# A change to a kernel

A Trainium2 kernel in Tile. Each change is traced through the code before it is run; then its result is given, and at the end why.

## The inputs

From the reference program:

~~~python
D_MODEL = 2048
BATCH = 1
SEQ = 256
DEPTH = 1
N_META = 16
HEAD_DIM = 64
RWKV_HEADS = 16
RWKV_WIDTH = RWKV_HEADS * HEAD_DIM
FOX_HEADS = 16
FOX_WIDTH = FOX_HEADS * HEAD_DIM
DECAY_LORA = 96
AAA_LORA = 96
GATE_LORA = 256
D_FF = -(-8 * D_MODEL // (3 * 256)) * 256
Q_BLOCK = 128
RMS_EPS = 1e-6
GN_EPS = 64e-5
ATTN_SCALE = HEAD_DIM ** -0.5
RWKV_SPLITS = (RWKV_WIDTH, 2 * RWKV_WIDTH, 3 * RWKV_WIDTH,
               3 * RWKV_WIDTH + DECAY_LORA, 3 * RWKV_WIDTH + DECAY_LORA + AAA_LORA)
RWKV_COLS = 3 * RWKV_WIDTH + DECAY_LORA + AAA_LORA + GATE_LORA
FOX_SPLITS = (FOX_WIDTH, 2 * FOX_WIDTH, 3 * FOX_WIDTH)
FOX_COLS = 3 * FOX_WIDTH + FOX_HEADS
N_IN = RWKV_COLS + FOX_COLS + 2 * D_MODEL
kernel_name = 'hybrid_rwkv7_fox_meta_gated_block'
F32 = jnp.float32
_drawn_inputs = setup_inputs
def setup_inputs(seed: int = 0) -> dict:
    key = jax.random.key(seed)
    ks = jax.random.split(key, 24)
    nrm = lambda k, shape, scale: jax.random.normal(k, shape, F32) * scale
    Dp = DEPTH
    return {
        'x': nrm(ks[0], (BATCH, SEQ, D_MODEL), 1.0),
        'meta_tokens': nrm(ks[1], (N_META, D_MODEL), 1.0),
        'norm1_g': 1.0 + nrm(ks[2], (Dp, D_MODEL), 0.05),
        'w_in': nrm(ks[3], (Dp, D_MODEL, N_IN), D_MODEL ** -0.5),
        'rwkv_mu': jax.random.uniform(ks[4], (Dp, RWKV_COLS), F32, 0.0, 1.0),
        'rwkv_w0': jax.random.uniform(ks[5], (Dp, RWKV_WIDTH), F32, -5.0, -1.0),
        'rwkv_w2': nrm(ks[6], (Dp, DECAY_LORA, RWKV_WIDTH), 0.5 * DECAY_LORA ** -0.5),
        'rwkv_a0': nrm(ks[7], (Dp, RWKV_WIDTH), 0.1),
        'rwkv_a2': nrm(ks[8], (Dp, AAA_LORA, RWKV_WIDTH), 0.5 * AAA_LORA ** -0.5),
        'rwkv_g2': nrm(ks[9], (Dp, GATE_LORA, RWKV_WIDTH), GATE_LORA ** -0.5),
        'rwkv_k_k': 0.85 + nrm(ks[10], (Dp, RWKV_WIDTH), 0.05),
        'rwkv_k_a': 1.0 + nrm(ks[11], (Dp, RWKV_WIDTH), 0.05),
        'rwkv_r_k': nrm(ks[12], (Dp, RWKV_HEADS, HEAD_DIM), 0.1),
        'rwkv_gn_w': 1.0 + nrm(ks[13], (Dp, RWKV_WIDTH), 0.05),
        'rwkv_gn_b': nrm(ks[14], (Dp, RWKV_WIDTH), 0.01),
        'fox_q_norm_g': 1.0 + nrm(ks[15], (Dp, HEAD_DIM), 0.05),
        'fox_k_norm_g': 1.0 + nrm(ks[16], (Dp, HEAD_DIM), 0.05),
        'fox_f_bias': jax.random.uniform(ks[17], (Dp, FOX_HEADS), F32, 1.0, 4.0),
        'w_branch_a': nrm(ks[18], (Dp, RWKV_WIDTH, D_MODEL), RWKV_WIDTH ** -0.5),
        'w_branch_b': nrm(ks[19], (Dp, FOX_WIDTH, D_MODEL), FOX_WIDTH ** -0.5),
        'w_o': nrm(ks[20], (Dp, D_MODEL, D_MODEL), D_MODEL ** -0.5),
        'norm2_g': 1.0 + nrm(ks[21], (Dp, D_MODEL), 0.05),
        'w_gate_up': nrm(ks[22], (Dp, D_MODEL, 2 * D_FF), D_MODEL ** -0.5),
        'w_down': nrm(ks[23], (Dp, D_FF, D_MODEL), D_FF ** -0.5),
    }
def setup_inputs(seed=0):
    import zlib
    import numpy as np
    out = dict(_drawn_inputs(seed))
    spreads = {}
    factors = {'rwkv_w2': 6.449,
     'rwkv_a0': 4.238,
     'rwkv_k_k': 21.54,
     'rwkv_k_a': 3.464,
     'rwkv_gn_w': 3.502,
     'rwkv_gn_b': 28.693,
     'fox_q_norm_g': 7.979,
     'fox_k_norm_g': 5.95}
    for name, (base, spread) in spreads.items():
        noise = np.random.default_rng([zlib.crc32(name.encode()), seed]).standard_normal(out[name].shape)
        drawn = base * np.exp(spread * noise) if base else spread * noise
        out[name] = __import__('jax').numpy.asarray(drawn.astype(out[name].dtype))
    for name, factor in factors.items():
        out[name] = (out[name] * factor).astype(out[name].dtype)
    return out
~~~

## The kernel

This version passes the check below. Parts that the changes do not touch are left out, as marked.

~~~python
import math
from contextlib import ExitStack
import concourse.bass as bass
import concourse.tile as tile
from concourse import mybir
from concourse._compat import with_exitstack
from concourse.masks import make_identity
F32 = mybir.dt.float32
F32R = mybir.dt.float32r
I32 = mybir.dt.int32
AF = mybir.ActivationFunctionType
ALU = mybir.AluOpType
AX = mybir.AxisListType
PSUM = bass.MemoryType.PSUM
DRAM = bass.MemoryType.DRAM
P = 128
D = 2048
NMETA = 16
T = 256
L = NMETA + T
HD = 64
MR = HD + NMETA
W = 1024
DFF = 5632
RMS_EPS = 1e-6
GN_EPS = 64e-5
KAPPA = math.exp(-0.5)
NEG = -1.0e30
R1, R2 = 0.703952253, 2.38924456
ROOT = 0.375 * R1
KT = D // P
C_FOX = 3520
C_FL = 6592
C_GATE = 6608
COLS = {}
NCOL = 0
for _n, _k in (("n1", 16), ("mu", 24), ("mu_w", 1), ("mu_a", 1), ("mu_g", 2), ("w0", 8), ("a0", 8), ("k_k", 8),
               ("k_a", 8), ("r_k", 8), ("gn_w", 8), ("gn_b", 8), ("q_g", 1), ("k_g", 1), ("n2", 16)):
    COLS[_n] = NCOL
    NCOL += _k
NLO = 464
RAWB = 4
WB = 4
ZB = 6
MB = 4
EB = 8
GATEB = 3
PSM = 4
WCOLS = 4 * L
PLACE = (0, 16, 24)
APART = (1, 32, 32)
PLACE_T = (8, 16)
SHIFT = 96
LANES = 108
BETWEEN = 2
MIX = 0.47
FAST = list(range(4, 14))
SLOW = [i for i in range(22) if i not in FAST]
ORDER = [SLOW[:4] + [i for pair in zip(FAST, SLOW[4:] + FAST[-1:]) for i in pair],
         SLOW[:1] + [i for pair in zip(FAST, SLOW[1:]) for i in pair] + SLOW[11:]]
# ... lines 61 to 67 stand in the diff
HOP = 3050
SPREAD = 12000
PREP = 5200
LANE = 24000
GAP = 250
HOLD = 3500
LERP = 2800
BIAS = 30000
STEP = 1000
NORM = 6500
SUMS = 3500
X_V = 1900
X_SC = 1600
X_EXP = 1100
X_DIV = 2600
X_PT = 2000
X_PT0 = 4400
Y_SQ = 1400
N_SUM = 2000
N_FIRST = 1800
N_ROOT = 3600
Y_KK = 2900
Y_DECAY = 1400
Y_AB = 6000
Y_MAT = 2900
Y_NEXT = 5200
Y_BONUS = 1200
Y_TRBK = 1400
Y_TRV = 1100
Y_TR0 = 1600
Y_RHS = 1400
Y_U = 1400
Y_XT = 1400
Y_QT = 1200
Y_GN = 1400
FORGET = 14000
SCALES = 2500
@with_exitstack
def hybrid_block(ctx, tc, A, out, dbg=None):
    nc = tc.nc
    dbg = dbg or {}
    x = A["x"][0]
    w_in = A["w_in"][0]
    def dump(name, ap):
        if name in dbg:
            nc.sync.dma_start(dbg[name], ap)
    cp = ctx.enter_context(tc.tile_pool(name="cp", bufs=1))
    wp = ctx.enter_context(tc.tile_pool(name="wp", bufs=1))
    psm = ctx.enter_context(tc.tile_pool(name="psm", bufs=PSM, space=PSUM))
    psa = ctx.enter_context(tc.tile_pool(name="psa", bufs=8 - PSM, space=PSUM))
    dp = ctx.enter_context(tc.tile_pool(name="dp", bufs=1, space=DRAM))
    def main_ps(name):
        return psm.tile([P, 512], F32, tag="main", name=name)
    def aux_ps(name):
        return psa.tile([P, 512], F32, tag="aux", name=name)
    ident = cp.tile([P, P], F32, tag="ident", name="ident")
    make_identity(nc, ident)
    bones = cp.tile([P, P], F32R, tag="bones", name="bones")
    bsum = cp.tile([P, 2], F32, tag="bsum", name="bsum")
    nc.gpsimd.memset(bsum, 0.0)
    mup = cp.tile([P, P], F32, tag="mup", name="mup")
    cmask = cp.tile([P, P], F32, tag="cmask", name="cmask")
    nc.gpsimd.memset(cmask, 0.0)
    nc.gpsimd.affine_select(out=cmask, in_=cmask, compare_op=ALU.is_ge, fill=NEG, base=0,
                            pattern=[[-1, P]], channel_multiplier=1)
    for h in range(2):
        rows = slice(h * HD, (h + 1) * HD)
        nc.gpsimd.memset(bsum[rows, h:h + 1], 1.0)
        nc.gpsimd.memset(mup[rows, :], 1.0)
        for i, op in enumerate((ALU.is_gt, ALU.is_ge)):
            v = mup[rows, i * HD:(i + 1) * HD]
# ... lines 139 to 197 left out
    raw0 = wp.tile([P, 1024], F32, tag="raw", name="raw", bufs=RAWB)
# ... lines 199 to 209 left out
    def xsplit(i, m):
        k = 2 * i + m
        src, sc = (xs[i][:, m, :], vc("n1", k)) if k > 0 else (x0[:, :L], x0[:, L:])
        nc.scalar.activation(xh[:, k, :], src, AF.Copy, scale=sc)
        nc.vector.scalar_tensor_tensor(xl[:, k, :], src, sc, xh[:, k, :].bitcast(F32),
                                       op0=ALU.mult, op1=ALU.subtract)
    def squares(i):
        if i == 0:
            for m, src in enumerate((x0[:, :L], xs[0][:, 1, :])):
                nc.scalar.activation(xsum[:, m, :], src, AF.Square)
            return
        nc.scalar.activation(xs[i], xs[i], AF.Square)
        nc.vector.tensor_tensor(xsum, xsum, xs[i], op=ALU.add)
    def rsqrt_steps(pool, y, x, shape, tag):
        t = shape if pool is None else pool.tile(shape, F32, tag=tag, name=tag)
        nc.vector.tensor_scalar(y.bitcast(I32), x.bitcast(I32), -0.5, 1595932665.0, op0=ALU.mult, op1=ALU.add)
        nc.vector.tensor_tensor(t, y, y, op=ALU.mult)
        nc.vector.scalar_tensor_tensor(t, x, -1.0, t, op0=ALU.mult, op1=ALU.mult)
        nc.vector.scalar_tensor_tensor(y, t, R2, y, op0=ALU.add, op1=ALU.mult)
# ... lines 229 to 231 left out
        nc.vector.scalar_tensor_tensor(t, t, 10.0 / 3.0, t, op0=ALU.add, op1=ALU.mult)
        nc.vector.tensor_scalar(t, t, ROOT, 5.0 * ROOT, op0=ALU.mult, op1=ALU.add)
# ... lines 234 to 238 left out
    def rstd1():
        parts = [et(f"{n}1").bitcast(F32R) for n in ("xqh", "xql")]
        split(*parts, xsum)
        def back():
# ... lines 243 to 246 left out
            nc.vector.tensor_scalar(ms, ps, 1.0 / D, RMS_EPS, op0=ALU.mult, op1=ALU.add)
# ... lines 248 to 258 left out
    def wload(parts, n, between=None, lay=None):
        raw = wp.tile([P, 1024], F32, tag="raw", name="raw", bufs=RAWB)
        wh = wp.tile([P, WCOLS], F32R, tag="wh", name="wh", bufs=WB)
        wl = wp.tile([P, WCOLS], F32R, tag="wl", name="wl", bufs=WB)
        if lay is not None:
            (_, _, shape, ((_, src),)), = parts
            odd, *first = lay
            nc.sync.dma_start(raw.rearrange("p (k c) -> p k c", c=shape[1]), src)
            if odd is None:
                rr = raw.rearrange("p (r c) -> p r c", c=T)
                th, tl = (t.rearrange("p (r c) -> p r c", c=L)[:, :, s:s + T] for t, s in zip((wh, wl), first))
            else:
                rr = raw.rearrange("p (j q c) -> p q j c", q=2, c=shape[1])
                th, tl = ((t if odd else t[:, s:s + 1024]).rearrange("p (q e) -> p q e", q=2)
                          [:, :, odd and s:(odd and s) + 512].rearrange("p q (j c) -> p q j c", c=shape[1])
                          for t, s in zip((wh, wl), first))
            nc.scalar.activation(th, rr, AF.Copy)
            nc.vector.tensor_tensor(tl, rr, th.bitcast(F32), op=ALU.subtract)
            return [(th, tl)]
        res = []
        for prow, c0, shape, srcs in parts:
# ... lines 280 to 283 left out
            kw = {f"d{i}": d for i, d in enumerate(shape)}
            def v(t):
                return t[:prow, c0:c0 + size].rearrange(f"p ({names}) -> p {names}", **kw)
            for sel, src in srcs:
                nc.sync.dma_start(v(raw)[sel], src)
# ... lines 289 to 291 left out
            nc.scalar.activation(wh[:prow, cs_], raw[:prow, cs_], AF.Copy)
            nc.vector.tensor_tensor(wl[:prow, cs_], raw[:prow, cs_], wh[:prow, cs_].bitcast(F32), op=ALU.subtract)
# ... lines 294 to 296 left out
    def kblock(ap):
        return ap.rearrange("(k p) c -> p k c", p=P)
    def mm3(ps, wh, wl, ah, al, first, last):
        nc.tensor.matmul(ps, wh, ah, start=first, stop=False)
        nc.tensor.matmul(ps, wh, al, start=False, stop=False)
# ... lines 302 to 346 left out
    def run(jobs):
        for load, mul in jobs:
# ... lines 349 to 361 left out
    def halves(dst, ps):
        nc.scalar.activation(dst, ps[:, :T], AF.Copy)
        nc.vector.tensor_tensor(dst, dst, ps[:, T:], op=ALU.add)
    def cm_jobs(wap, nk, act, n0, n, post, alloc=main_ps, name="cm", two=True, lay=PLACE):
# ... lines 366 to 368 left out
        def mk(q):
            def load():
                return wload([(P, 0, [kb, cols], [((ALL,), kblock(wap[q * kb * P:(q + 1) * kb * P, :]))])], 1024,
# ... lines 372 to 391 left out
    def lerp(ps, rows, mucol, dst, full, later=None):
# ... lines 393 to 401 left out
        if later is None:
            nc.vector.tensor_tensor(d[:rows, :n], pr, cu, op=ALU.subtract)
        else:
            nc.gpsimd.tensor_tensor(d[:rows, :n], pr, cu, op=ALU.subtract)
        def finish():
            nc.vector.scalar_tensor_tensor(dst, d[:rows, :n], mucol, cu, op0=ALU.mult, op1=ALU.add)
# ... lines 408 to 415 left out
    def split(hi, lo_, src):
        nc.scalar.activation(hi, src, AF.Copy)
        nc.vector.tensor_tensor(lo_, src, hi.bitcast(F32), op=ALU.subtract)
# ... lines 419 to 430 left out
    def lora_jobs():
        box = []
        def mk(q):
            def load():
                raw = raw0 if q == 0 else wp.tile([P, 1024], F32, tag="raw", name="raw", bufs=RAWB)
                wh = wp.tile([P, WCOLS], F32R, tag="wh", name="wh", bufs=WB)
                wl = wp.tile([P, WCOLS], F32R, tag="wl", name="wl", bufs=WB)
                if q > 0:
                    nc.sync.dma_start(raw[:, :2 * NLO], A["lora"][q])
                if 0 < q < 7:
                    xload(q + 1)
                for k in range(2):
                    cs = slice(k * NLO, (k + 1) * NLO)
                    if q == 0 and k == 0:
                        nc.vector.tensor_copy(wh[:, cs], raw[:, cs])
                    xsplit(q, k)
                    if q > 0 or k > 0:
                        nc.scalar.activation(wh[:, cs], raw[:, cs], AF.Copy)
                    nc.vector.tensor_tensor(wl[:, cs], raw[:, cs], wh[:, cs].bitcast(F32), op=ALU.subtract)
# ... lines 450 to 453 left out
            def mul(w):
# ... lines 455 to 459 left out
                for k in range(2):
                    kt = q * 2 + k
                    if q == 0:
                        for i, (w_, x_) in enumerate(((wh, xh), (wh, xl), (wl, xh))):
                            for ps, c0, m, n0, n in outs:
                                nc.tensor.matmul(ps[:m, :n], w_[:, k, c0:c0 + m], x_[:, kt, n0:n0 + n],
# ... lines 466 to 472 left out
                if q == 7:
                    for i, rows in enumerate((96, 112)):
# ... lines 475 to 486 left out
    def lora_post(pw, pa, pg0, pg1):
# ... lines 488 to 490 left out
        split(twh, twl, tw[:96, :L])
        ad = zt_("ad")
        lerp(pa, 96, vc("mu_a")[:96], ad[:96, :L], True)
        split(adh, adl, ad[:96, :L])
        nc.vector.tensor_tensor(fl[flr, :], pa[flr, :L], rsb[flr], op=ALU.mult)
        nc.vector.tensor_scalar(fl[flr, :], fl[flr, :], vc("mu_a")[flr], None, op0=ALU.add)
        for i, pg in enumerate((pg0, pg1)):
# ... lines 498 to 500 left out
            split(sgh[:, i, :], sgl[:, i, :], sg[:, :T])
    def forget_gate():
# ... lines 503 to 507 left out
        nc.vector.scalar_tensor_tensor(fa[flr, :L], fl[flr, :], 0.0, fa[flr, :L], op0=ALU.min, op1=ALU.subtract)
        nc.vector.tensor_tensor_scan(fc[flr, :], ones[flr, 0:1].to_broadcast([16, L]),
                                     fa[flr, :L], 0.0, op0=ALU.mult, op1=ALU.add)
# ... lines 511 to 531 left out
    def head_sums(dst, sqs, name):
# ... lines 533 to 537 left out
        return [(dst[:, 4 * i:4 * i + 4], ps[:, 4 * i:4 * i + 4]) for i in range(2)]
    def head_norms(xs, root, dst, floor, name):
        parts = []
        for m in range(2):
            hi, lo_ = (zt_(f"{n}{name}{m}")[:, :L].bitcast(F32R) for n in ("nh", "nl"))
            split(hi, lo_, xs[m])
# ... lines 544 to 546 left out
        for m in range(2):
            ps = aux_ps(f"{name}{m}")[:, :L]
            for i, part in enumerate(parts[m]):
# ... lines 550 to 563 left out
        for m in range(2):
            nc.vector.tensor_tensor(xs[m], xs[m], zs[m], op=ALU.mult)
            nc.vector.scalar_tensor_tensor(ys[m], xs[m], -3.0, ys[m], op0=ALU.add, op1=ALU.mult)
            nc.vector.scalar_tensor_tensor(dst[:, m, :], ys[m], -0.5, dst[:, m, :], op0=ALU.mult, op1=ALU.mult)
    def rwkv_jobs(g):
# ... lines 569 to 572 left out
        jobs = []
        def post(nm, off, full):
            def f(pss):
                for m in range(2):
                    mc = vc("mu", off // P + g * 2 + m)
                    dst = box[nm]
                    lerp(pss[m], P, mc, dst[:, m, :] if full else dst[:, m, :T], full, box["done"])
            return f
        for nm, off, full in (("k", 1024, True), ("v", 2048, True), ("r", 0, False)):
            n0, n = (0, L) if full else (14, T + 2)
            jobs += cm_jobs(w_in[:, off + c0:off + c0 + 256], KT, xhl, n0, n, post(nm, off, full), name=f"{nm}{g}", lay=APART)
        def load():
            cs_ = slice(c0, c0 + 256)
            return wload([(96, 0, [2, 256], [((ALL, 0), A["rwkv_w2"][0][:, cs_]), ((ALL, 1), A["rwkv_a2"][0][:, cs_])]),
                          (P, 512, [2, 256], [((ALL,), kblock(A["rwkv_g2"][0][:, cs_]))])], 1024)
        def mul(w):
# ... lines 589 to 597 left out
            with tc.manual_schedule(engines={nc.scalar.engine}):
                for m in range(2):
                    nc.scalar.activation(gg[:, m, :], pgs[m], AF.Copy)
                for nm, i, dh, dl, bname in (("sig", 0, twh, twl, "w0"), ("aa", 1, adh, adl, "a0")):
                    dst = box[nm] = et(f"{nm}{g}")
                    for m in range(2):
# ... lines 604 to 606 left out
                        nc.scalar.activation(dst[:, m, :], ps, AF.Sigmoid, bias=vc(bname, 2 * g + m))
                nc.scalar.preload_act_table_set("natural_log_exp_and_others")
            spawn(rwkv_bg(g, box), HOP)
        jobs.append((load, mul))
        return jobs
    def hb(h):
# ... lines 613 to 615 left out
    def bcast(ap, n):
        return ap.unsqueeze(1).to_broadcast([P, n, ap.shape[1]])
    def rwkv_bg(g, box):
# ... lines 619 to 625 left out
        for m in range(2):
            nc.vector.tensor_scalar(kf[:, m, :], ag[:, m, :], 1.0, vi("k_a", m), op0=ALU.subtract, op1=ALU.mult)
        nc.vector.scalar_tensor_tensor(kf, kf, 1.0, kr, op0=ALU.add, op1=ALU.mult)
# ... lines 629 to 636 left out
        yield from head_norms([sq[:, m, :] for m in range(2)], root, kk,
                              lambda x_, ps: nc.vector.tensor_scalar(x_, ps, 1e-24, None, op0=ALU.max), f"ss{g}")
        yield Y_KK
        cs = et(f"cs{g}")
        for m in range(2):
            nc.vector.tensor_tensor_scan(cs[:, m, :], scanm, sg_[:, m, :], 0.0, op0=ALU.mult, op1=ALU.add)
        dd = et(f"dd{g}")
        ex = sg_
        nc.vector.tensor_tensor(ex, cs, sg_, op=ALU.subtract)
# ... lines 646 to 656 left out
        def scaled(i, src):
            body = lambda t: t[:, :, NMETA:].rearrange("p m (c t) -> p m c t", t=HD)
            nc.vector.tensor_tensor(bk[:, :, :, i, :], body(src), body(di), op=ALU.mult)
            nc.vector.tensor_tensor(bk0[:, :, i, 0:NMETA], src[:, :, 0:NMETA], di[:, :, 0:NMETA], op=ALU.mult)
# ... lines 661 to 670 left out
        split(*parts, sq[:, :, :T])
# ... lines 672 to 675 left out
        for m in range(2):
            pss = [aux_ps(f"mat{g}{m}{h}") for h in range(2)]
            for c in range(4):
                for h in range(2):
                    pe_mm(pss[h][:, c * P:(c + 1) * P], bk[hb(h), m, c].rearrange("p x t -> p (x t)"),
                                     ar[hb(h), :, m, tok(c)], start=True, stop=True)
            for h in range(2):
                nc.vector.tensor_tensor(NK[:, h, 4 * m:4 * m + 4, :], pss[h].rearrange("p (c w) -> p c w", w=P),
                                        bcast(mup, 4), op=ALU.mult)
# ... lines 685 to 687 left out
        for m in range(2):
            for h in range(2):
                pe_mm(pss[h][:MR, m * NMETA:(m + 1) * NMETA], bk0[hb(h), m].rearrange("p x t -> p (x t)")[:, :MR],
                      ar[hb(h), 0, m, 0:NMETA], start=True, stop=True)
# ... lines 692 to 710 left out
        for h in range(2):
            for m in range(2):
                nc.gpsimd.tensor_copy(NK[0:HD, h, 4 * m:4 * m + 4, 0:HD],
                                      ar[hb(h), 0, m, NMETA:].rearrange("p (c t) -> p c t", t=HD))
        yield Y_NEXT
        bo = ot(f"bo{g}")
        for m in range(2):
            ps = aux_ps(f"bs{g}{m}")[:, :T]
            for i, part in enumerate(parts):
# ... lines 720 to 722 left out
            nc.gpsimd.tensor_scalar(bo[:, m, :], bo[:, m, :], vi("gn_b", m), None, op0=ALU.add)
# ... lines 724 to 740 left out
        for cc in range(2):
            nc.scalar.activation(SV[HD:, :, cc::2, :].rearrange("p h i d -> p i h d"),
                                 ps[hb(cc), :].rearrange("p (i h d) -> p i h d", h=2, d=HD), AF.Copy)
# ... lines 744 to 759 left out
        for s_ in range(31):
# ... lines 761 to 764 left out
            nc.vector.tensor_tensor(xv, xv, tv, op=ALU.add)
# ... lines 766 to 777 left out
        def step(c, S, BK, SV, NK, X, Y):
# ... lines 779 to 784 left out
            for m, h in mh:
                pe_mm(ps[hb(h), m * HD:(m + 1) * HD], NK[:, h, ii(m), 0:HD], SV[:, h, ii(m), :],
# ... lines 787 to 791 left out
            for m, h in mh:
                pe_mm(ps[hb(h), m * HD:(m + 1) * HD], X[hb(h), ii(m), :], R[hb(h), m, :],
                                 start=True, stop=True)
            if not first:
                psy = aux_ps(f"y{g}{c}")
                for m, h in mh:
                    pe_mm(psy[hb(h), m * HD:(m + 1) * HD], ar[hb(h), 1, m, tok(c)], S0[hb(h), m, :],
# ... lines 799 to 802 left out
            if not last:
                ps = aux_ps(f"s{g}{c}")
                for m, h in mh:
                    pe_mm(ps[hb(h), m * HD:(m + 1) * HD], BK[:, h, ii(m), :], SV[:, h, ii(m), :],
                                     start=True, stop=True)
            if not first:
                for m, h in mh:
                    pe_mm(psy[hb(h), m * HD:(m + 1) * HD], NK[:, h, ii(m), HD:], SV[:, h, ii(m), :],
                          start=False, stop=True, skip=True)
            if not last:
                S2 = st_(f"S{g}{c}")
                dcb = dc[:, :, c + 1:c + 2].to_broadcast([P, 2, HD])
                src = pv2(ps)
                if not first:
                    Sa = st_(f"Sa{g}{c}")
                    nc.vector.tensor_tensor(Sa, src, S0, op=ALU.add)
                    src = Sa
                for h in range(2):
                    nc.vector.tensor_tensor(SVm[0:HD, h, c + 1:c + 6:4, :], src[hb(h)], dcb[hb(h)], op=ALU.mult)
                nc.vector.tensor_tensor(S2, src, dcb, op=ALU.mult)
# ... lines 823 to 855 left out
        nc.vector.tensor_reduce(s1, Y, axis=AX.X, op=ALU.add)
        nc.vector.tensor_scalar(s1, s1, 1.0 / HD, None, op0=ALU.mult)
        nc.vector.tensor_tensor(Y, Y, s1.unsqueeze(2).to_broadcast([P, 8, HD]), op=ALU.subtract)
# ... lines 859 to 861 left out
        nc.vector.tensor_reduce(s2, ysq, axis=AX.X, op=ALU.add)
        nc.vector.tensor_scalar(s1, s2, 1.0 / HD, GN_EPS, op0=ALU.mult, op1=ALU.add)
# ... lines 864 to 870 left out
        for cc in range(2):
            for h in range(2):
                dst = yg[hb(h)].rearrange("p m (e f t) -> p m e f t", f=2, t=HD)[:, :, :, cc, :]
                src = ps[hb(cc), :].rearrange("p (m e h t) -> p m e h t", m=2, e=2, h=2)[:, :, :, h, :]
                if h == cc:
                    nc.scalar.activation(dst, src, AF.Copy)
                else:
                    nc.vector.tensor_copy(dst, src)
        for m in range(2):
            nc.vector.scalar_tensor_tensor(yg[:, m, :], yg[:, m, :], vi("gn_w", m), bo[:, m, :],
                                           op0=ALU.mult, op1=ALU.add)
# ... lines 882 to 890 left out
    def fox_jobs(g):
# ... lines 892 to 895 left out
        jobs = []
# ... lines 897 to 901 left out
        def q_norms(sqs):
            for i, (d, ps) in enumerate(head_sums(hs, sqs, f"fss{g}")):
                nc.vector.tensor_scalar(d, ps, 1.0 / HD, eps1[:, i:i + 1], op0=ALU.mult, op1=ALU.add)
# ... lines 905 to 907 left out
        def k_norms(sqs):
# ... lines 909 to 911 left out
            yield from head_norms(sqs, root, kn,
                                  lambda x_, ps: nc.vector.scalar_tensor_tensor(
                                      x_, ps, 1.0 / HD, epsw, op0=ALU.mult, op1=ALU.add), f"fk{g}")
            ready.append(1)
        def post(dst, n):
            def f(pss):
                sqs = []
                for m in range(2):
                    ps = pss[m]
                    if dst is vv:
                        nc.scalar.activation(dst[:, m, :], ps[:, :n], AF.Copy)
                        continue
                    sq = sqf(m)
                    if dst is qn:
                        halves(dst[:, m, :], ps)
                        nc.scalar.activation(sq[:, :n], dst[:, m, :], AF.Square)
                    else:
                        nc.scalar.activation(sq, ps[:, :n], AF.Square)
                        nc.scalar.activation(dst[:, m, :], ps[:, :n], AF.Copy, scale=qk8)
                    sqs.append(sq)
                if dst is vv:
                    spawn(fox_bg(g, qn, kn, vv, hs, hr, ready), HOP)
                else:
                    spawn((q_norms if dst is qn else k_norms)(sqs), SUMS)
            return f
        for off, dst, n0, n in ((0, qn, NMETA, T), (1024, kn, 0, L), (2048, vv, 0, L)):
            jobs += cm_jobs(w_in[:, off + c0:off + c0 + 256], KT, xhl, n0, n, post(dst, n), name=f"f{off}{g}",
                            lay=PLACE if dst is qn else APART)
        return jobs
    def fox_bg(g, qn, kn, vv, hs, hr, ready):
# ... lines 942 to 959 left out
        def biases(m):
# ... lines 961 to 964 left out
            for h in range(2):
                for t, b_ in enumerate((b1[:, h, :], bias[:, h, :])):
                    nc.gpsimd.tensor_scalar(b_, bias[:, h, :NMETA + (t + 1) * P], cq[:, t, h0 + h:h0 + h + 1],
                                            hs[:, qc(t, m, h)], op0=ALU.add, op1=ALU.mult)
            nc.gpsimd.tensor_tensor(b1[:, :, d0], b1[:, :, d0], cmb, op=ALU.add)
            nc.gpsimd.tensor_tensor(bias[:, :, d1], bias[:, :, d1], cmb, op=ALU.add)
            return b1, bias
        nq = [NMETA + P, L]
        def scores(m, b1, bias):
# ... lines 974 to 976 left out
            for t in range(2):
                for h in range(2):
                    pe_mm(pss[h][:, cq_[t]], qn[hb(h), m, t * P:(t + 1) * P], kn[hb(h), m, :nq[t]],
                          start=True, stop=True)
            for t in range(2):
                n = nq[t]
                for h in range(2):
# ... lines 984 to 986 left out
                    nc.vector.tensor_tensor_reduce(s[:, :n], pss[h][:, cq_[t]], bb, 1.0, -3.0e38, op0=ALU.add,
# ... lines 988 to 996 left out
        for m in range(2):
# ... lines 998 to 1018 left out
            for i in range(3):
                for h in range(2):
                    vs = slice(m * P + h * HD, m * P + (h + 1) * HD)
                    o = po[hb(h), :T]
# ... lines 1023 to 1036 left out
    todo = [(j, b) for j in range(8) for b in range(2)]
# ... lines 1038 to 1044 left out
    def gate_jobs():
        j, b = todo.pop(0)
        def post(pss):
            for m in range(2):
                if gt is None:
# ... lines 1050 to 1052 left out
                    spilled.add((j, b))
# ... lines 1054 to 1062 left out
    while len(todo) > 1:
# ... lines 1064 to 1079 left out
    def split_group(g):
        for dst, src in ((yas, ya), (ybs, yb)):
            gs = slice(2 * g, 2 * g + 2)
            split(dst[:, gs, 0, NMETA:], dst[:, gs, 1, NMETA:], src[:, gs])
    def branch_jobs(j):
# ... lines 1085 to 1088 left out
        jobs = []
        def post(b):
            def f(pss):
                if b == 0:
                    tf = tl.rearrange("p b m t -> p (b m) t")
                    nc.vector.tensor_tensor(tf, tf, bcast(rsb[:, NMETA:], 4), op=ALU.mult)
# ... lines 1095 to 1097 left out
                if b == 1:
                    nc.vector.tensor_tensor(tl[:, 0], tl[:, 0], tl[:, 1], op=ALU.add)
                    split(mgh[:, 2 * j:2 * j + 2, :], mgl[:, 2 * j:2 * j + 2, :], tl[:, 0])
            return f
        for b, (wn, act) in enumerate((("w_branch_a", yas), ("w_branch_b", ybs))):
            jobs += cm_jobs(A[wn][0][:, j * 256:(j + 1) * 256], 8, act, NMETA, T, post(b),
                            alloc=aux_ps, name=f"br{b}{j}", two=False, lay=APART)
        return jobs
    ahead = gate_jobs()
    for g, job in enumerate(ahead):
        run([job])
# ... lines 1109 to 1130 left out
    def sums_of_tokens(sr, name, u0, u1, turned):
        (a11, a21), (a12, a22) = ((u[:, :P], u[:, P:]) for u in (u0, u1))
        sx = sr[:, 1].bitcast(F32)
        if turned:
            for n, x_, y_ in ((0, a21, a22), (1, sx[:, 0], a11)):
                nc.vector.scalar_tensor_tensor(sx[:, n], x_, -1.0, y_, op0=ALU.mult, op1=ALU.subtract)
        else:
            for n, x_, y_, op in ((0, a21, a22, ALU.add), (1, sx[:, 0], a11, ALU.subtract)):
                nc.vector.tensor_tensor(sx[:, n], x_, y_, op=op)
        for n, x_, y_ in ((2, a11, a21), (3, a12, sx[:, 1])):
            nc.vector.tensor_tensor(sx[:, n], x_, y_, op=ALU.subtract)
        yield LATER
        split(sr[:, 0], sr[:, 1], sx)
        d = dp.tile([P, 2, 4, P], F32, tag=name, name=name)
        nc.gpsimd.dma_start(d, sr.bitcast(F32))
        return d
    hsd = []
    def tm_jobs(wap, nk, ah, al, post, name, lay=PLACE_T):
        box = []
        def mk(q):
            def load():
                return wload([(P, 0, [2, 512], [((ALL,), kblock(wap[q * 256:(q + 1) * 256, :]))])], 1024,
                             lay=(None, *lay))
            def mul(w):
# ... lines 1155 to 1157 left out
                end = q == nk // 2 - 1
                for k, t in ((0, 0), (1, 0), (0, 1), (1, 1)):
# ... lines 1160 to 1167 left out
                    if end and k == 1:
# ... lines 1169 to 1171 left out
    for j in range(4):
        js = slice(j * 512, (j + 1) * 512)
        nc.sync.dma_start(hh[:, :, js], x[:, js].rearrange("(t p) c -> p t c", p=P))
        def post(t, ps, j=j, js=js):
            nc.vector.tensor_tensor(hh[:, t, js], ps, hh[:, t, js], op=ALU.add)
# ... lines 1177 to 1182 left out
            for k in range(4 * j, 4 * j + 4):
# ... lines 1184 to 1188 left out
                split(hts[:, k, 0, NMETA:], hts[:, k, 1, NMETA:], tmp)
                tmps.append(tmp)
                if k % 2:
                    sr = wo.tile([P, 2, 4, P], F32R, tag="hs", name=f"hs{k // 2}r", bufs=2)
                    sums = sums_of_tokens(sr, f"hs{k // 2}", *tmps[-2:], True)
                    try:
                        while True:
                            next(sums)
                    except StopIteration as e:
                        hsd.append(e.value)
        run(tm_jobs(A["w_o"][0][:, js], KT, mgh, mgl, post, f"wo{j}"))
    finish_job()
    nc.vector.tensor_reduce(rs2, ss2, axis=AX.X, op=ALU.add)
    ms2 = hp.tile([P, 2], F32, tag="ms2", name="ms2")
    nc.vector.tensor_scalar(ms2, rs2, 1.0 / D, RMS_EPS, op0=ALU.mult, op1=ALU.add)
    rsqrt_small(hp, rs2, ms2, [P, 2], "rst2")
    wo_pool.__exit__(None, None, None)
    mg_pool.__exit__(None, None, None)
    ys_pool.__exit__(None, None, None)
    y_pool.__exit__(None, None, None)
    ap_pool = tc.tile_pool(name="ap", bufs=1, side="right", reuse_waits="tile")
    acp = ap_pool.__enter__()
    NF = DFF // P
    act = {}
    def room(half, j, name, dtype=F32):
        return acp.tile([P, 4, T], dtype, tag=f"{half}{j}", name=name)
    def act_of(j):
        if j not in act:
            act[j] = [room(half, j, f"ac{half}{j}", F32R) for half in "hl"]
        return act[j]
    wgu = A["w_gate_up"][0]
    ssd = {}
    gu_pool = tc.tile_pool(name="gu", bufs=1, reuse_waits="tile")
    gu = gu_pool.__enter__()
    obs = gu.tile([P, 2, P], F32, tag="bu", name="ob")
    for tag, n, dtype, bufs in (("bv", 256, F32, 1), ("fh", 784, F32R, 1), ("fl", 784, F32R, 1), ("ub", 1024, F32, 1),
                                ("hb", 1024, F32, 1), ("fr", 1024, F32, 2)):
        gu.tile([P, n], dtype, tag=tag, name=f"{tag}0", bufs=bufs)
    for t in range(2):
        nc.vector.tensor_copy(obs[:, t], rs2[:, t:t + 1].to_broadcast([P, P]))
    def spread():
        prb = aux_ps("prb")[:, :T]
        for t in range(2):
            pe_tr(prb[:, t * P:(t + 1) * P], obs[:, t], ident)
        nc.vector.tensor_copy(rsb2, prb)
        return
        yield
    spawn(spread(), SPREAD)
    def home(t):
        return t.rearrange("p (a n c) -> p a n c", a=2, n=4)
    homes = [home(gu.tile([P, 1024], F32R, tag=f"home{i}", name=f"home{i}")) for i in (2, 3, 0, 1)]
    homes = homes[2:] + homes[:2]
    for j in PLAIN[-2:]:
        homes += [home(room(half, j, f"home{half}{j}", F32R).rearrange("p m c -> p (m c)")) for half in "hl"]
    def gates_of(j):
        return room(*(("l", BLOCK[-1]) if j == PLAIN[-2] else ("h", j)), f"gates{j}")
    def plain_jobs(j):
        gs = []
        rb = bcast(rsb2, 4)
        def post_gate(pss):
            g = gates_of(j)
            gs.append(g)
            for m in range(4):
                halves(g[:, m], pss[m])
            def rest():
                nc.vector.tensor_tensor(g, g, rb, op=ALU.mult)
                yield LATER
                nc.scalar.activation(g, g, AF.Silu)
            spawn(rest(), LATER)
        def post_up(pss):
            ub = gu.tile([P, 4, T], F32, tag="ub", name=f"ub{j}")
            for m in range(4):
                halves(ub[:, m], pss[m])
            def rest():
                nc.vector.tensor_tensor(ub, ub, gs[0], op=ALU.mult)
                yield LATER
# ... lines 1265 to 1276 stand in the diff
        return (cm_jobs(wgu[:, j * 512:(j + 1) * 512], KT, hts, NMETA, T, post_gate, name=f"gt{j}")
                + cm_jobs(wgu[:, DFF + j * 512:DFF + (j + 1) * 512], KT, hts, NMETA, T, post_up, alloc=aux_ps if j == PLAIN[-1] else main_ps, name=f"up{j}"))
    def token(i, k, t):
        at = NMETA + t * P
        return tuple(hts[:, 2 * i + k, a, at:at + P] for a in range(2))
    def block_jobs(j):
        gbs = []
        def group(col, post, name):
            box = []
            def mk(i):
                src = wgu[i * 256:(i + 1) * 256, col + j * 512:col + (j + 1) * 512]
                first, end = i == 0, i == KT // 2 - 1
                raws = []
# ... lines 1290 to 1301 stand in the diff
                    w = [wp.tile([P, WCOLS], F32R, tag=t, name=t, bufs=WB)[:, c:c + 1024]
                         for t, c in zip(("wh", "wl"), PLACE_T)]
                    split(*w, raws[0])
                    return w
                def product(at, a, w, n, opens=False, closes=False):
                    o = box[0][at]
                    hi, lo_ = (x_[:, n * 256:(n + 1) * 256] for x_ in w)
                    nc.tensor.matmul(o, a[0], hi, start=first and opens, stop=False, skip_group_check=True)
                    nc.tensor.matmul(o, a[1], hi, start=False, stop=False, skip_group_check=True)
                    nc.tensor.matmul(o, a[0], lo_, start=False, stop=end and closes, skip_group_check=True)
                    slot(3 * 256 / 2.4)
                def s_of(n):
                    return tuple(homes[i][:, a, n, :] for a in range(2))
                def mul0(w):
                    if first:
                        b = [aux_ps(f"{name}{n}") for n in range(4)]
# ... lines 1318 to 1330 stand in the diff
            return [mk(i) for i in range(KT // 2)]
# ... lines 1332 to 1338 stand in the diff
                nc.vector.tensor_tensor(o, a, b, op=ALU.add)
        def post_gate(ps):
            gb = gates_of(j).rearrange("p (t m) c -> p t (m c)", t=2)
            gbs.append(gb)
            sums(gb, ps, f"bg{j}")
            def rest():
                for t in range(2):
                    nc.scalar.activation(gb[:, t], gb[:, t], AF.Silu, scale=rs2[:, t:t + 1])
                return
                yield
            spawn(rest(), 2 * LATER)
        def post_up(ps):
            hb = gu.tile([P, 2, 512], F32, tag="hb", name=f"hb{j}")
            sums(hb, ps, f"bh{j}")
            def turn():
                nc.vector.tensor_tensor(hb, hb, gbs[0], op=ALU.mult)
                yield FOLD
                pts = [aux_ps(f"bt{j}{b}") for b in range(2)]
                for b, pt in enumerate(pts):
                    for m in range(2):
                        for t in range(2):
                            c = (2 * b + m) * P
                            pe_tr(pt[:, m * T + t * P:m * T + (t + 1) * P], hb[:, t, c:c + P], ident)
                yield LATER
                for b, pt in enumerate(pts):
                    split(*(t[:, 2 * b:2 * b + 2] for t in act_of(j)), pt.rearrange("p (m t) -> p m t", m=2))
            spawn(turn(), LATER)
        return [group(0, post_gate, f"bg{j}"), group(DFF, post_up, f"bh{j}")]
    def nudge(w):
        lo_ = w[0][1]
        while len(lo_.shape) > 2:
            lo_ = lo_[:, 0]
        nc.gpsimd.tensor_copy(hp.tile([P, 1], F32, tag="nudge", name="nudge"), lo_[:, 0:1].bitcast(F32))
    firm = tc.manual_schedule(engines={e.engine for e in (nc.tensor, nc.vector, nc.scalar, nc.gpsimd, nc.sync)})
    firm.__enter__()
# ... lines 1374 to 1383 stand in the diff
        w = load()
        queue.append((mul, w))
        if len(queue) > AHEAD:
            mul, v = queue.pop(0)
            mul(v)
# ... lines 1389 to 1395 stand in the diff
    drain()
    firm.__exit__(None, None, None)
    wdn = A["w_down"][0]
    fast = FAST
    def tokens(i, k, t):
        return [a[:, 2 * (i % 2) + k, t * P:(t + 1) * P] for a in act_of(i // 2)]
    finish_job()
    gu_pool.__exit__(None, None, None)
    ht_pool.__exit__(None, None, None)
    dn_pool = tc.tile_pool(name="dnp", bufs=1, reuse_waits="tile")
    dn = dn_pool.__enter__()
    sst = dn.tile([P, len(fast), 2, 3, P], F32R, tag="sst", name="sst")
    hh = dn.tile([P, 2, D], F32, tag="hh", name="hh2")
    def sums_of(i):
        nc.gpsimd.dma_start(sst[:, fast.index(i)], ssd[i][:, :, :3])
        for a, t in enumerate(tokens(i, 0, 1)):
            nc.gpsimd.dma_start(t, ssd[i][:, a, 3])
    def a_of(i, k, t):
        return tokens(i, k, t)
    def s_of(i, n):
        return a_of(i, 0, 1) if n == 3 else tuple(sst[:, fast.index(i), a, n, :] for a in range(2))
    def rows(ap):
        return ap.rearrange("p (r c) -> p r c", c=T)
    def product(ps, a, w, half, first, last):
        o = ps.rearrange("p (a c) -> p a c", a=2)
        hi, lo_ = (x_[:, 2 * half:2 * half + 2] for x_ in w)
        nc.tensor.matmul(o, a[0], hi, start=first, stop=False)
        nc.tensor.matmul(o, a[1], hi, start=False, stop=False)
        nc.tensor.matmul(o, a[0], lo_, start=False, stop=last)
        slot(3 * 512 / 2.4)
    def split_tiles():
        return [wp.tile([P, WCOLS], F32R, tag=t, name=t, bufs=WB).rearrange("p (r c) -> p r c", c=L)[:, :, s:s + T]
                for t, s in zip(("wh", "wl"), PLACE_T)]
    def slow_jobs(i, cg, cs, end):
        def mk(x_):
            def load():
                j = 2 * cg + x_
                return wload([(P, 0, [2, 512], [((ALL,), kblock(wdn[i * 256:(i + 1) * 256, j * 512:(j + 1) * 512]))])],
                             1024, lay=(None, *PLACE_T))
            def mul(w):
                if not cs:
                    cs.extend(main_ps(f"dn{cg}{n}") for n in range(4))
                first = i == ORDER[cg][0]
                for t in range(2):
                    for k in range(2):
                        product(cs[2 * t + x_], a_of(i, k, t), w[0], k, first and k == 0, end and k == 1)
                    if end:
                        post(cg, t, x_, cs[2 * t + x_])
            return load, mul
        return [mk(0), mk(1)]
    def fetch(i, cg):
        q = dn.tile([P, 2, 1024], F32, tag="q", name=f"q{cg}{i}", bufs=2)
        for k in range(2):
            nc.sync.dma_start(q[:, k, :], wdn[i * 256 + k * P:i * 256 + (k + 1) * P, cg * 1024:(cg + 1) * 1024])
        return q
    def fast_jobs(i, cg, q, cs, ps, end):
        ts = []
        def tile_of():
            ts.append(dn.tile([P, 2, 512], F32, tag="tt", name="tt", bufs=2))
            return ts[-1]
        def half_split(src, n=4):
            w = split_tiles()
            split(*(t[:, :n] for t in w), rows(src)[:, :n])
            return w
        def load0():
            w = half_split(q[:, 0], 2)
            nc.vector.tensor_tensor(tile_of(), q[:, :, 512:], q[:, 0].rearrange("p (x c) -> p x c", x=2),
                                    op=ALU.subtract)
            return w
        def load1():
            w = half_split(q[:, 1])
            t = tile_of()
            nc.vector.tensor_tensor(t[:, 0], q[:, 1, 512:], ts[0][:, 0], op=ALU.subtract)
            nc.vector.tensor_tensor(t[:, 1], q[:, 1, :512], t[:, 0], op=ALU.subtract)
# ... lines 1470 to 1475 left out
        def mul0(w):
            if not ps:
                ps.extend(aux_ps(f"dnp{cg}{n}") for n in range(4))
            product(ps[0], a_of(i, 0, 0), w, 0, first, end)
        def mul1(w):
            product(cs[1], s_of(i, 3), w, 1, False, False)
            product(cs[0], a_of(i, 1, 0), w, 0, False, False)
        def mul2(w):
            product(ps[1], s_of(i, 0), w, 0, first, end)
            product(ps[3], s_of(i, 2), w, 1, first, end)
        def mul3(w):
            product(ps[2], s_of(i, 1), w, 0, first, end)
            product(cs[2], a_of(i, 1, 1), w, 1, False, False)
            if end:
                sums_of_products(cg, ps)
        return [(load0, mul0), (load1, mul1), (load2, mul2), (load3, mul3)]
    def scaled(t, o, x_):
        nc.vector.scalar_tensor_tensor(o, x_, rs2[:, t:t + 1], o, op0=ALU.mult, op1=ALU.add)
    def sums_of_products(cg, ps):
        p1, p5, p6, p7 = ps
        h11, h12, h21, h22 = (hh[:, t, (2 * cg + x_) * 512:(2 * cg + x_ + 1) * 512] for t in range(2) for x_ in range(2))
        u = dn.tile([P, 512], F32, tag="u", name=f"u{cg}", bufs=1)
        nc.scalar.activation(u, p1, AF.Copy)
        nc.vector.tensor_tensor(u, p6, u, op=ALU.add)
        for o, x_ in ((h11, p1), (h12, p5), (h12, u)):
            scaled(0, o, x_)
        nc.vector.tensor_tensor(u, p7, u, op=ALU.add)
        for o, x_ in ((h22, p5), (h21, u), (h22, u)):
            scaled(1, o, x_)
    def post(cg, t, x_, ps):
        j = 2 * cg + x_
# ... lines 1507 to 1529 left out
    for cg in range(2):
        cs, ps = [], []
        for i in ORDER[cg]:
            if i in QUICK[cg]:
                at = quads.index((i, cg)) + 1
                if at < len(quads):
                    got[quads[at]] = fetch(*quads[at])
# ... lines 1537 to 1598 left out
~~~

## The check

Each version is built for the chip and then run in the instruction-level simulator with its race detector on. The run must end, and the outputs must be finite and agree with the reference within bounds. A version can fail by a data race, a semaphore race, a deadlock, NaN or inf, wrong values, a read of memory that it has not written, or a refusal by the build. The simulator fills memory that was never written with NaN and refuses most reads of bytes that still belong to an earlier tile. Tile gives a tile its slot at its first write; tiles of one tag take their slots in the order in which the code first writes them, while other ready work may be reordered; a deadlock over slots is found when the kernel is built. The race detector takes semaphore waits and drains, with what follows from them, as order. Queue order serves between TensorE's matmuls and transposes, except in the row-tile case below; on another engine it does not order a compute instruction's write after an earlier compute instruction's read, whatever the distance. It also counts as data races, when nothing orders them, two engines on one PSUM bank and 32-partition quadrant, reads included; two matmuls from different row tiles of one tiling mode into one bank and quadrant; and two Pool instructions in which different Q7 cores both read or both write the same 16 partitions, the cores being counted from each operand's start partition. A wait on an engine's compute instruction covers its earlier compute instructions. Most reads of SBUF or PSUM bytes last written under another tensor's name are refused, padding included.

## Change 1, to the kernel above

~~~diff
--- before.py
+++ after.py
@@ -61,7 +61,8 @@
 QUICK = [FAST[:-1], FAST]
 PLAIN = list(range(8))
 BLOCK = list(range(8, 11))
-STARTS = (6, 23, 42, 59, 78, 95)
+SPANS = ((8, 26, (11, 17, 21)), (28, 43, ()), (45, 62, (51, 59)), (64, 80, (75,)), (82, 99, (85, 93)),
+         (101, 116, ()))
 FOLD = 6000
 AHEAD = 3
 LATER = 2500
@@ -1265,12 +1266,9 @@
                 split(*act_of(j), ub)
                 for i in range(2):
                     if 2 * j + i in FAST:
-                        yield LATER
+                        yield (i + 1) * LATER
                         shape = "p (a n c) -> p a n c"
-                        if i == 0 and j < PLAIN[-2]:
-                            sr = room("l", BLOCK[-1], f"ss{2 * j + i}r", F32R).rearrange("p m c -> p (m c)")
-                        else:
-                            sr = gu.tile([P, 1024], F32R, tag="hb", name=f"ss{2 * j + i}r")
+                        sr = room("l", BLOCK[-1], f"ss{2 * j + i}r", F32R).rearrange("p m c -> p (m c)")
                         ssd[2 * j + i] = yield from sums_of_tokens(sr.rearrange(shape, a=2, n=4), f"ss{2 * j + i}",
                                                                    ub[:, 2 * i], ub[:, 2 * i + 1], False)
             spawn(rest(), LATER)
@@ -1290,12 +1288,14 @@
                 def load0():
                     raw = gu.tile([P, 1024], F32, tag="fr", name="fr", bufs=2)
                     raws.append(raw)
-                    nc.sync.dma_start(raw.rearrange("p (k c) -> p k c", c=512), kblock(src))
+                    rn = raw.rearrange("p (n c) -> p n c", c=256)
+                    for k, to in enumerate((rn[:, 0::3], rn[:, 1:3])):
+                        nc.sync.dma_start(to, src[k * P:(k + 1) * P, :].rearrange("p (x c) -> p x c", x=2))
                     w = [gu.tile([P, 784], F32R, tag=t, name=t)[:, c:c + 768] for t, c in zip(("fh", "fl"), PLACE_T)]
-                    split(*w, raw[:, 256:])
-                    b12, b11, b22, b21 = (raw[:, n * 256:(n + 1) * 256] for n in range(4))
-                    for o, x_, y_, op in ((b11, b11, b12, ALU.subtract), (b12, b22, b12, ALU.subtract),
-                                          (b22, b22, b11, ALU.add), (b21, b21, b22, ALU.subtract)):
+                    split(*w, raw[:, :768])
+                    b11, b21, b22, b12 = (raw[:, n * 256:(n + 1) * 256] for n in range(4))
+                    nc.vector.tensor_tensor(rn[:, 0::3], rn[:, 0::2], bcast(b12, 2), op=ALU.subtract)
+                    for o, x_, y_, op in ((b22, b22, b11, ALU.add), (b21, b21, b22, ALU.subtract)):
                         nc.vector.tensor_tensor(o, x_, y_, op=op)
                     return w
                 def load1():
@@ -1318,13 +1318,13 @@
                         box.append({n: b[c // 2][:, (c % 2) * 256:(c % 2 + 1) * 256]
                                     for c, n in enumerate(("p1", "c12", "c11", None, "p7", "p5", "p6", "c21"))})
                     product("p1", token(i, 0, 0), w, 0, True)
-                    product("c12", s_of(3), w, 1, False, True)
-                    product("c11", token(i, 1, 0), w, 2, True, True)
+                    product("c12", s_of(3), w, 2, False, True)
+                    product("c11", token(i, 1, 0), w, 1, True, True)
                 def mul1(w):
-                    product("p7", s_of(2), w, 0, True)
-                    product("p5", s_of(0), w, 1, False, True)
+                    product("p7", s_of(2), w, 3, True)
+                    product("p5", s_of(0), w, 0, False, True)
                     product("p6", s_of(1), w, 2, True)
-                    product("c21", token(i, 1, 1), w, 3, False, True)
+                    product("c21", token(i, 1, 1), w, 1, False, True)
                     if end:
                         post(box[0])
                 return [(load0, mul0), (load1, mul1)]
@@ -1332,7 +1332,7 @@
         def sums(dst, ps, name):
             u, v = (gu.tile([P, 256], F32, tag=n, name=f"{name}{n}") for n in ("bu", "bv"))
             def at(t, x_):
-                return dst[:, t, 256 * (1 - x_):256 * (2 - x_)]
+                return dst[:, t, 256 * x_:256 * (x_ + 1)]
             nc.scalar.activation(u, ps["p1"], AF.Copy)
             for o, a, b in ((at(0, 0), ps["c11"], u), (u, ps["p6"], u), (v, ps["p5"], u), (at(0, 1), ps["c12"], v),
                             (u, ps["p7"], u), (at(1, 0), ps["c21"], u), (at(1, 1), ps["p5"], u)):
@@ -1374,10 +1374,11 @@
     plain = [job for j in PLAIN for job in plain_jobs(j)]
     groups = [g for j in BLOCK for g in block_jobs(j)]
     todo, at = [], 0
-    for n, g in zip(STARTS, groups):
-        for i, job in enumerate(job for block in g for job in block):
-            todo += plain[at:n + i] + [job]
-            at = n + i
+    for (n, end, spare), g in zip(SPANS, groups):
+        jobs = [job for block in g for job in block]
+        for p, job in zip([p for p in range(n, end + 1) if p not in spare], jobs):
+            todo += plain[at:p] + [job]
+            at = p
     todo += plain[at:]
     queue, loads = [], list(zip(homes, hsd))
     for n, (load, mul) in enumerate(todo):
@@ -1389,7 +1390,7 @@
         if loads and isinstance(w[0], tuple):
             if n > 1:
                 nudge(w)
-            if n % 2 or n == 0 or n > STARTS[0]:
+            if n % 2 or n == 0 or n > SPANS[0][0]:
                 nc.gpsimd.dma_start(*loads.pop(0))
     for mul, v in queue:
         mul(v)
~~~

### Trace

1. Hunks in the diff's order.
 - `STARTS` becomes `SPANS` with six entries; it moves block jobs among plain jobs.
 - `rest` in `plain_jobs`: the pause becomes `(i + 1) * LATER`, and `sr` always takes tag `l10` (one slot) instead of sometimes tag `hb`.
 - `load0`: two DMAs into `raw` through `rn`, slot order b11, b21, b22, b12; the split covers `raw[:, :768]`; one strided subtract replaces two.
 - `mul0` and `mul1`: the weight index `n` is renumbered.
 - `sums.at`: the column halves are no longer swapped.
 - The `todo` loop, and the threshold for home loads (6 becomes 8).

2. Are there exactly 16 places per group? A group has KT//2 = 8 blocks of 2 jobs. The spans give 19-3, 16, 18-2, 17-1, 18-2 and 16, all 16, so `zip` drops nothing. The plain jobs number 8 x 2 x 8 = 128, and 116 is below that. In the first group `todo` is plain[0:8], job, plain[8:9], job, and so on.

3. Does the new layout hold the right blocks? `rn[:, 0::3]` is slots 0 and 3 and receives rows k=0, x=0 and 1: b11 and b12. `rn[:, 1:3]` receives k=1: b21 and b22. The names `b11, b21, b22, b12` match. Each DMA has 128 partitions, and together they write all 1024 columns before the split reads 768.

4. Products of `mul0`. The old split held b11, b22, b21 as n = 0, 1, 2; the new one holds b11, b21, b22. p1 uses 0 (b11), c12 uses 2 (b22), c11 uses 1 (b21). Each keeps its block.

5. The fused subtract writes slots 0 and 3 from slots 0 and 2 minus b12, which is slot 3. Is b12 overwritten before its second use? Elements 0 to 255 write slot 0 only. Elements 256 to 511 write slot 3 at the very element being read. The Trainium skill's VectorE page says `tensor_tensor` has no two-port mode, so the halves are not streamed concurrently; overlap is element on itself. Results: b11-b12 and b22-b12. Then b22 += slot 0 and b21 -= new b22, as before.

6. `mul1`: slots are now b11', b21', b22', b12'. p7 uses 3, where it had b12' at 0; p5 uses 0, p6 uses 2, c21 uses 1. All match. Old b11 was columns 256:512 and `at(t, 0)` pointed there; now both are 0:256. Gate and up halves use the same `at`, so the values stay.

7. Home loads. Pops fall at todo indices 0, 1, 3, 5, 7, 9, 11, 13. Home 0 is first used by the job at index 8, home 1 not before 12, home 7 much later. Every load precedes its reader.

8. Homes 4 to 7 live in rooms h6, l6, h7, l7. `gates7` takes h7 at plain[119], after its last reader at place 114. `act_of(6)` takes h6 and l6 after plain[111]. The last group reads home 5 (l6) at places 111 and 112, so the last read comes after plain[111]. Does `split(*act_of(j), ub)` come first? It waits `LATER` twice, 5000; place 112 is the next mul and counts 4 x 320 = 1280. The read is issued first.

9. Tag l10 holds in turn the ten `sr` tiles, `gates6` and the act of block 10. For j=5, post at plain[95]: the second `sr` is first written at about 2500+2500+2500+2500+5000 = 15000. `gates6` is first written at plain[103]. A plain job takes about 2560, taking a hi/lo product pair as 768 columns; the mul itself is left out. So 8 x 2560 plus seven block jobs is about 28000, and `gates6` comes later. For j=6, `gates6` is last read by the multiply with `gs[0]`, before `sr` is written. `ss13r` begins near 15000 after plain[111]; the last group ends near 16000, and its act split follows 2500+6000+2500 later, near 27000. The order is sr, then act, with the DMA out of `sr` awaited through Tile. `ub` is rewritten 16 plain jobs later, about 41000 or more on.

10. PSUM aux slots (four). After an up group, `turn` needs two for `bt`, at 2500+6000 = 8500. The gap to the next group shrinks from four plain jobs (place 38 to 42) to two (43 to 45). Is a full set of four taken before `bt`? From the end of place 43: plain 43 and 44 reach 5120, job 45 (three products) 6080, plain 45 reaches 8640, job 46 starts there. Job 45 writes only b0 (p1, c12) and b1 (c11). The `bt` transposes come due at 8500 and, with 320 steps, are issued at the last step of plain 45, taking the two remaining slots.

11. Job 46 then first writes b2 and b3 and must wait for `bt`. The splits that free it are issued about 2500 later on ScalarE and VectorE. Do those queues wait on TensorE work past job 46? Before them comes `load` of job 48, whose `wh` slot was plain 45's, multiplied before job 46. The block's `fh` and `fl` belong to `load0` jobs, and job 47's load needs only job 45's mul. No cycle; TensorE merely stalls. Had `bt` been issued after p6 of job 46, it would find no slot and the stream would lock. The margin is a few steps, and `slot`'s body is left out, so this stays the weak place. Places 80, 82 and 83 have the same spacing; ss8's split falls nearby but needs only l10, long free.

12. After place 116, four plain jobs (10240) precede up7, which takes four aux. `bt` (8500) is before it; two of up7's banks wait for the splits near 11000, issued during plain[120] on other engines whose earlier loads need only slots up to plain 119. This closes.

13. `spread` at 12000 takes its bank before place 8 (about 20480), and `bu` is free before the first `sums`. Tag `hb` now serves only blocks 37 places apart, so it loses a contender.

14. Weighing: the algebra, layout and first writes all close. The riskiest access is the `bt` transposes between jobs 45 and 46, held by `yield FOLD` at 8500 against 8640. The remaining doubt is a slot deadlock if the unseen clock counts otherwise. The forecast is a pass.

Verdict before the run: it passes the check (chance of passing: 75 in 100).

### Result

The version passed the check. It also gave the right result on a Trainium2 chip.

## Why change 1 passed

A near version deadlocked:

~~~text
DeadlockException: Deadlock detected!
Tile wh_14920 (needed by I-14923, InstActivation from kernel.py::276) is waiting for a slot of tag 'wh' (without tag= or offset=, a tile's tag is its name) of pool 'wp' (bufs=4); all of that tag's slots are held by wh_14815, wh_14843, wh_14866, wh_14888.
Tile bt100_14899 (needed by I-14901, InstMatmult from kernel.py::322) is waiting for a slot of tag 'aux' of pool 'psa' (bufs=4); all of that tag's slots are held by up7_0_14820, up7_1_14821, up7_2_14822, up7_3_14823.
[cut]
~~~

From that version to this one:

~~~diff
--- before.py
+++ after.py
@@ -63,5 +63,5 @@
 BLOCK = list(range(8, 11))
 SPANS = ((8, 26, (11, 17, 21)), (28, 43, ()), (45, 62, (51, 59)), (64, 80, (75,)), (82, 99, (85, 93)),
-         (101, 120, (113, 115, 117, 119)))
+         (101, 116, ()))
 FOLD = 6000
 AHEAD = 3
~~~

The tightest resource is tag `aux` of `psa`: `bufs=8 - PSM`, four slots. `up7` allocates from it (`alloc=aux_ps if j == PLAIN[-1]`), and so do `bt100` and `bt101` of block 10's `turn`. The `up7` sums run over plain[120] to plain[127] and free nothing before their last product.

`(101, 116, ())` leaves plain[116:120], about 4 x 2560 = 10240, between the last block job and `up7`. The transposes fall due at 2500 + 6000 = 8500, so they are issued first. Two `up7` tiles then only wait for the splits that read `bt`.

The near version's `(101, 120, (113, 115, 117, 119))` also gives 16 places, but its last block job stands directly before plain[120]. At 8500, likely in the fourth `up7` job, all four slots are held; the message lists `up7_0` to `up7_3`. `bt100` stands before the remaining `up7` matmuls on TensorE, so those slots cannot be freed. `wh_14920` likely waits because TensorE never finishes the held weights.

The deciding rule, from code and message: where `tc.manual_schedule` fixes TensorE's order, a group holding every slot until its end must not have taken the last of them when a transpose needing one is issued before that end. The near version's build gave no program; this version also ran correctly on the chip.

The trace in hindsight. Step 12 decided it: four plain jobs, 10240 against 8500, put `bt` ahead of `up7`. The near version removes exactly that gap. Steps 10 and 11 describe the same lock at places 45 and 46. Step 14 ranks that place riskiest; the near run broke at the last group, and both versions share the spans 28 to 43 and 45 to 62.

Step 13 is false in "blocks 37 places apart": the up groups end at 43, 80 and 116, so the gaps are 37 and 36. Nothing rests on it.

The clock in steps 8 to 12 rests on `slot` and on `cm_jobs`' products, both left out. The pass settles step 14's doubt about a slot deadlock for this schedule; the margin at place 45 itself is not measured.

To carry over. When a schedule moves interleaved jobs, place each delayed PSUM user on the issue clock and check that a slot is free then, above all before a group that holds every slot of the tag until its end.
